# A change to a kernel

A Trainium2 kernel in Tile. Each change is traced through the code before it is run; then its result is given, and at the end why.

## The inputs

From the reference program:

~~~python
D_MODEL = 2048
BATCH = 1
SEQ = 512
DEPTH = 1
HEAD_DIM = 128
ROPE_THETA = 10000.0
BLOCK = 128
A_PATTERNS = ((128, 1), (512, 4), (2048, 16))
A_HEADS_PER_GROUP = 4
A_GROUPS = len(A_PATTERNS)
A_HEADS = A_HEADS_PER_GROUP * A_GROUPS
A_QKV = A_HEADS * HEAD_DIM
A_OUT = A_HEADS_PER_GROUP * HEAD_DIM
B_Q_HEADS = 8
B_KV_HEADS = 2
B_GROUP = B_Q_HEADS // B_KV_HEADS
B_WINDOW = 128
B_Q = B_Q_HEADS * HEAD_DIM
B_KV = B_KV_HEADS * HEAD_DIM
IN_COLS = 3 * A_QKV + B_Q + 2 * B_KV + 2 * D_MODEL
PEER_HEADS = 8
PEER_QDIM = 256
PEER_HALF = PEER_QDIM // 2
N_KEYS = 128
N_EXPERTS = N_KEYS * N_KEYS
PEER_TOPK = 16
PEER_CHUNK = 128
PLE_DIM = 256
LN_EPS = 1e-5
DN_ALPHA = (2 * DEPTH) ** 0.25
DN_BETA = (8 * DEPTH) ** -0.25
kernel_name = "hybrid_dilated_swa_peer_deepnorm"
_drawn_inputs = setup_inputs
def setup_inputs(seed: int = 0) -> dict:
    key = jax.random.key(seed)
    ks = jax.random.split(key, 18)
    f = jnp.float32
    def nrm(k, shape, scale):
        return jax.random.normal(k, shape, f) * scale
    return {
        "x": nrm(ks[0], (BATCH, SEQ, D_MODEL), 1.0),
        "p": nrm(ks[1], (DEPTH, BATCH, SEQ, PLE_DIM), 1.0),
        "w_in": nrm(ks[2], (DEPTH, D_MODEL, IN_COLS), D_MODEL ** -0.5),
        "sinks": nrm(ks[3], (DEPTH, B_Q_HEADS), 0.5),
        "w_branch_a": nrm(ks[4], (DEPTH, A_OUT, D_MODEL), A_OUT ** -0.5),
        "w_branch_b": nrm(ks[5], (DEPTH, B_Q, D_MODEL), B_Q ** -0.5),
        "w_out": nrm(ks[6], (DEPTH, D_MODEL, D_MODEL), DN_BETA * D_MODEL ** -0.5),
        "ln1_g": 1.0 + nrm(ks[7], (DEPTH, D_MODEL), 0.02),
        "ln1_b": nrm(ks[8], (DEPTH, D_MODEL), 0.02),
        "peer_wq": nrm(ks[9], (DEPTH, D_MODEL, PEER_HEADS * PEER_QDIM), D_MODEL ** -0.5),
        "peer_subkeys": nrm(ks[10], (DEPTH, PEER_HEADS, 2, N_KEYS, PEER_HALF), PEER_HALF ** -0.5),
        "peer_u": nrm(ks[11], (DEPTH, N_EXPERTS, D_MODEL), D_MODEL ** -0.5),
        "peer_v": nrm(ks[12], (DEPTH, N_EXPERTS, D_MODEL), DN_BETA * PEER_HEADS ** -0.5),
        "ple_gate": nrm(ks[13], (DEPTH, D_MODEL, D_MODEL), D_MODEL ** -0.5),
        "ple_proj": nrm(ks[14], (DEPTH, PLE_DIM, D_MODEL), DN_BETA * PLE_DIM ** -0.5),
        "ln2_g": 1.0 + nrm(ks[15], (DEPTH, D_MODEL), 0.02),
        "ln2_b": nrm(ks[16], (DEPTH, D_MODEL), 0.02),
    }
def setup_inputs(seed=0):
    import zlib
    import numpy as np
    out = dict(_drawn_inputs(seed))
    spreads = {}
    factors = {'sinks': 8.0, 'ln2_g': 2.748, 'ln2_b': 2.901}
    for name, (base, spread) in spreads.items():
        noise = np.random.default_rng([zlib.crc32(name.encode()), seed]).standard_normal(out[name].shape)
        drawn = base * np.exp(spread * noise) if base else spread * noise
        out[name] = __import__('jax').numpy.asarray(drawn.astype(out[name].dtype))
    for name, factor in factors.items():
        out[name] = (out[name] * factor).astype(out[name].dtype)
    return out
~~~

## The kernel

This version passes the check below. Parts that the changes do not touch are left out, as marked.

~~~python
import math
from contextlib import ExitStack
import concourse.bass as bass
import concourse.tile as tile
from concourse import mybir
from concourse.masks import make_identity
from concourse._compat import with_exitstack
F32 = mybir.dt.float32
F32R = mybir.dt.float32r
BF16 = mybir.dt.bfloat16
U32 = mybir.dt.uint32
AF = mybir.ActivationFunctionType
ALU = mybir.AluOpType
AX = mybir.AxisListType
PSUM = bass.MemoryType.PSUM
DRAM = bass.MemoryType.DRAM
P = 128
T = 512
# ... lines 19 to 26 stand in the diff
NEG = -3.0e38
GE = 8
HK = 128
@with_exitstack
def hybrid_layer(
    ctx: ExitStack,
    tc: tile.TileContext,
    xT: bass.AP,
    x: bass.AP,
    pT: bass.AP,
    w_z: bass.AP,
    w_v: bass.AP,
    rope: bass.AP,
    masks: bass.AP,
    sinks: bass.AP,
    w_br: bass.AP,
    w_out: bass.AP,
    ln1c: bass.AP,
    ln1: bass.AP,
    w_q: bass.AP,
    subk: bass.AP,
    iota: bass.AP,
    u_dense: bass.AP,
    u_rows: bass.AP,
    v_dense: bass.AP,
    v_rows: bass.AP,
    w_gate: bass.AP,
    w_proj: bass.AP,
    ln2: bass.AP,
    out: bass.AP,
):
    nc = tc.nc
    gp = ctx.enter_context(tc.tile_pool(name="gp", bufs=1))
    wp = ctx.enter_context(tc.tile_pool(name="wp", bufs=3))
    pp = ctx.enter_context(tc.tile_pool(name="pp", bufs=8, space=PSUM))
    dp = ctx.enter_context(tc.tile_pool(name="dp", bufs=1, space=DRAM))
    ident = gp.tile([P, P], F32, name="ident")
    make_identity(nc, ident)
    x_rows = x.rearrange("(n r) d -> r n d", r=NT)
    out_rows = out.rearrange("(n r) d -> r n d", r=NT)
    def bank(name, dt=F32):
        return pp.tile([P, 512], dt, tag="ps", name=name)
    last_lo = [None]
    def load_split(src, name, n=1024, eng=None):
        raw = wp.tile([P, 1024], F32, tag="raw", name=f"raw_{name}")
        nc.sync.dma_start(raw[:, :n], src)
        hi = wp.tile([P, 1024], F32R, tag="whi", name=f"whi_{name}")
        lo = wp.tile([P, 1024], F32R, tag="wlo", name=f"wlo_{name}")
        nc.scalar.activation(hi[:, :n], raw[:, :n], AF.Copy)
        last_lo[0] = (eng or nc.vector).tensor_sub(lo[:, :n], raw[:, :n], hi[:, :n])
        return hi, lo
    def mm3(ps, whi, wlo, mhi, mlo, start, stop, **kw):
        nc.tensor.matmul(ps, whi, mhi, start=start, stop=False, **kw)
        nc.tensor.matmul(ps, whi, mlo, start=False, stop=False, **kw)
        nc.tensor.matmul(ps, wlo, mhi, start=False, stop=stop, **kw)
    def slots(name):
# ... lines 83 to 97 stand in the diff
    wf = {}
    for u in range(KB // 2):
        raw = wp.tile([P, 1024], F32, tag="raw", name=f"raw_x{u}")
        nc.sync.dma_start(raw, xT[:, u * 1024:(u + 1) * 1024])
        if u % 4 == 0:
            for i in range(2):
                wf[i] = load_split(w_z[i][:, u * 256:u * 256 + 1024], f"first{i}_{u}")
        rv = raw.rearrange("p (k t) -> p k t", t=T)
        ks = slice(2 * u, 2 * u + 2)
        nc.scalar.activation(xs[0][:, ks, :], rv, AF.Copy)
        nc.vector.tensor_sub(xs[1][:, ks, :], rv, xs[0][:, ks, :])
        for i in range(2):
            hi, lo = wf[i]
            for kb in (2 * u, 2 * u + 1):
                s = slice((kb % 8) * P, (kb % 8 + 1) * P)
                mm3(first[i], hi[:, s], lo[:, s], xs[0][:, kb, :], xs[1][:, kb, :], kb == 0, kb == KB - 1)
    s1 = ctx.enter_context(ExitStack())
    op = s1.enter_context(tc.tile_pool(name="op", bufs=1))
    tp = s1.enter_context(tc.tile_pool(name="tp", bufs=17))
    sp = s1.enter_context(tc.tile_pool(name="sp", bufs=3))
    o_hi = op.tile([P, 12, T], F32R, name="o_hi")
    o_lo = op.tile([P, 12, T], F32R, name="o_lo")
    def t2k(name, dt=F32):
        return tp.tile([P, T], dt, tag="t2k", name=name)
    sa = ExitStack()
    ap_ = sa.enter_context(tc.tile_pool(name="ap", bufs=1))
    vp = sa.enter_context(tc.tile_pool(name="vp", bufs=2))
    rope_t = ap_.tile([P, 2, T], F32, name="rope_t")
# ... lines 126 to 137 left out
    def roped(cb, name, nat):
        ps = first[cb] if cb < 2 else column_block(w_z[cb], xs, name)
# ... lines 140 to 150 left out
    def transposed(blocks, name):
        ps = bank(f"pt_{name}")
        for i, b in enumerate(blocks):
            nc.tensor.transpose(ps[:, i * P:(i + 1) * P], b, ident)
        n = len(blocks) * P
        o = t2k(f"t_{name}")
        nc.scalar.activation(o[:, :n], ps[:, :n], AF.Copy)
        return o
    def store_o(ps, i, nat):
        hi, lo = o_hi[:, i, :], o_lo[:, i, :]
        if nat:
            hi, lo, src = natural(hi), natural(lo), natural_out(ps)
        else:
            src = ps
        nc.scalar.activation(hi, src, AF.Copy)
        nc.vector.tensor_sub(lo, src, hi)
    def score_max(o, s, mask, m):
        nc.vector.tensor_tensor_reduce(
            out=o, in0=s, in1=mask, scale=1.0, scalar=NEG, op0=ALU.add, op1=ALU.max, accum_out=m)
# ... lines 170 to 173 left out
    def a_v(j):
        vps = [bank(f"vps{j}_{tb}") for tb in range(NT)]
        for u in range(KB // 2):
            hi, lo = load_split(w_v[j][:, u * 768:(u + 1) * 768], f"v{j}_{u}", 768)
            for k in range(2):
                kb = 2 * u + k
                s = slice(k * 384, (k + 1) * 384)
                for tb in range(NT):
                    ts = slice(tb * P, (tb + 1) * P)
                    mm3(vps[tb][:, :384], xs[0][:, kb, ts], xs[1][:, kb, ts], hi[:, s], lo[:, s],
                        kb == 0, kb == KB - 1)
        v = vp.tile([P, NT, 384], F32, tag="v", name=f"v{j}")
        for tb in range(NT):
            nc.scalar.activation(v[:, tb, :], vps[tb][:, :384], AF.Copy)
        return v
    def a_scores(j, qk):
# ... lines 190 to 193 left out
        for r in range(NT):
            ps = bank(f"s{j}0{r}")
# ... lines 196 to 198 left out
            p0.append(o)
        for g in (1, 2):
            q, k = qk[g]
            ps = bank(f"s{j}{g}")
            o = t2k(f"p{j}{g}")
            for r in range(NT):
                c = slice(r * P, (r + 1) * P)
                nc.tensor.matmul(ps[:, c], q[:, c], k[:, c], start=True, stop=True)
            for r in range(NT):
                c = slice(r * P, (r + 1) * P)
                score_max(o[:, c], ps[:, c], m_g[g], m[:, g, r:r + 1])
            pr.append(o)
# ... lines 211 to 215 left out
        for r in range(NT):
            c = slice(r * P, (r + 1) * P)
            nc.scalar.activation(p0[r], p0[r], AF.Exp, bias=nm[:, r:r + 1], scale=SC,
                                 accum_out=l[:, 0, r:r + 1])
            for g in (1, 2):
                nc.scalar.activation(pr[g - 1][:, c], pr[g - 1][:, c], AF.Exp, bias=nm[:, r:r + 1],
                                     scale=SC, accum_out=l[:, g, r:r + 1])
# ... lines 223 to 226 left out
        for r in range(NT):
            c = slice(r * P, (r + 1) * P)
# ... lines 229 to 232 left out
    def a_out(j, v, p0, pr):
        po = bank(f"o{j}")
        for rk in range(NT):
            c = slice(rk * P, (rk + 1) * P)
            pt = transposed([p0[r][:, c] for r in range(NT)], f"{j}0{rk}")
            nc.tensor.matmul(po, v[:, rk, 0:P], pt, start=rk == 0, stop=False, skip_group_check=True)
        for g in (1, 2):
            pt = transposed([pr[g - 1][:, r * P:(r + 1) * P] for r in range(NT)], f"{j}{g}")
            for r in range(NT):
                c = slice(r * P, (r + 1) * P)
# ... lines 243 to 245 left out
    prev = None
    for j in range(4):
        qk = a_qk(j)
        if prev is not None:
            a_out(*prev)
        p0, pr = a_scores(j, qk)
        prev = (j, a_v(j), p0, pr)
    vb = vp.tile([P, NT, 384], F32, tag="v", name="vb")
    kbs = []
    for c in range(2):
        kbs.append(roped(24 + c, f"kb{c}", True))
    a_out(*prev)
    for c in range(2):
        ps = column_block(w_z[26 + c], xs, f"vb{c}")
        vt = t2k(f"vbt{c}")
        nc.scalar.activation(natural_out(vt), natural(ps), AF.Copy)
        pt = bank(f"pvb{c}")
        for tb in range(NT):
            nc.tensor.transpose(pt[:, tb * P:(tb + 1) * P], vt[:, tb * P:(tb + 1) * P], ident)
        nc.vector.tensor_copy(vb[:, :, c * P:(c + 1) * P], pt.rearrange("p (b d) -> p b d", d=P))
    def b_scores(h, q):
# ... lines 267 to 270 left out
        for half in range(2):
            ps = bank(f"sb{h}_{half}")
            o = t2k(f"pb{h}_{half}")
            for i in range(2):
                tb = 2 * half + i
                lo = 128 if tb == 0 else 0
                cs = slice(i * 256 + lo, i * 256 + 256)
                nc.tensor.matmul(ps[:, cs], q[:, tb * P:(tb + 1) * P],
                                 k[:, (tb - 1) * P + lo:(tb + 1) * P], start=True, stop=True)
            for i in range(2):
                tb = 2 * half + i
                lo = 128 if tb == 0 else 0
                cs = slice(i * 256 + lo, i * 256 + 256)
                score_max(o[:, cs], ps[:, cs], m_b[:, lo:256], m[:, tb:tb + 1])
            pr.append(o)
        nm = sp.tile([P, NT], F32, tag="bnm", name=f"bnm{h}")
        nc.vector.tensor_scalar(nm, m, SC, sink_t[:, h:h + 1], op0=ALU.mult, op1=ALU.max)
        e = sp.tile([P, NT], F32, tag="be", name=f"be{h}")
        nc.scalar.activation(e, nm, AF.Exp, bias=sink_t[:, h:h + 1], scale=-1.0)
        nc.vector.tensor_scalar_mul(nm, nm, -1.0)
        l = sp.tile([P, NT], F32, tag="bl", name=f"bl{h}")
        for tb in range(NT):
            lo = 128 if tb == 0 else 0
            cs = slice((tb % 2) * 256 + lo, (tb % 2) * 256 + 256)
            a = pr[tb // 2][:, cs]
            nc.scalar.activation(a, a, AF.Exp, bias=nm[:, tb:tb + 1], scale=SC, accum_out=l[:, tb:tb + 1])
        nc.vector.tensor_add(l, l, e)
        nc.vector.reciprocal(l, l)
        for tb in range(NT):
            lo = 128 if tb == 0 else 0
            cs = slice((tb % 2) * 256 + lo, (tb % 2) * 256 + 256)
            a = pr[tb // 2][:, cs]
            nc.vector.tensor_scalar_mul(a, a, l[:, tb:tb + 1])
        return pr
    def b_out(h, pr):
# ... lines 306 to 309 left out
        po = bank(f"ob{h}")
        vs = slice(c * P, (c + 1) * P)
        for tb in range(NT):
            cs = slice(tb * P, (tb + 1) * P)
            nc.tensor.matmul(po[:, cs], vb[:, tb, vs], pc[:, cs], start=tb == 0, stop=False,
                             skip_group_check=True)
        for tb in range(1, NT):
            cs = slice(tb * P, (tb + 1) * P)
            nc.tensor.matmul(po[:, cs], vb[:, tb - 1, vs], pv[:, (tb - 1) * P:tb * P], start=False,
# ... lines 319 to 322 left out
    for h in range(8):
        if h < 7:
            qs.append(roped(29 + h, f"qb{h + 1}", True))
        prs.append(b_scores(h, qs[h]))
        if h:
            b_out(h - 1, prs[h - 1])
    def gates(cb):
        r = []
        for i in range(2):
            ps = column_block(w_z[36 + 2 * cb + i], xs, f"g{cb}_{i}")
            g = t2k(f"g{cb}_{i}")
            nc.scalar.activation(g, ps, AF.Sigmoid)
            r.append(g)
# ... lines 336 to 339 left out
    sa.close()
    mp = s1.enter_context(tc.tile_pool(name="mp", bufs=11))
    def branch(cb, g):
        psa = bank(f"ba{cb}")
        psb = bank(f"bb{cb}")
        for u, n in ((0, 6), (6, 6)):
            hi, lo = load_split(w_br[cb][:, u * P:(u + n) * P], f"br{cb}_{u}", n * P)
            for k in range(n):
                kb = u + k
                s = slice(k * P, (k + 1) * P)
                ps = psa if kb < 4 else psb
                mm3(ps, hi[:, s], lo[:, s], o_hi[:, kb, :], o_lo[:, kb, :], kb in (0, 4), kb in (3, 11))
        m = mp.tile([P, T], F32, tag="mg", name=f"mg{cb}") if cb < 11 else t2k(f"mg{cb}")
# ... lines 353 to 356 left out
    merged = []
    for cb in range(KB):
        if cb + AHEAD < KB:
            pend.append(gates(cb + AHEAD))
        merged.append(branch(cb, pend[cb]))
    ms = slots("m")
    for cb in range(KB):
        nc.scalar.activation(ms[0][:, cb, :], merged[cb], AF.Copy)
        nc.vector.tensor_sub(ms[1][:, cb, :], merged[cb], ms[0][:, cb, :])
    s1.close()
# ... lines 367 to 386 stand in the diff
    nc.scalar.dma_start(lnb, ln1.partition_broadcast(P))
    st = yp.tile([P, NT, 4, 6], F32, name="st")
    mv = yp.tile([P, NT, 3], F32, name="mv")
    hs = ms
    def norm_stats(st_, mv_):
        nc.vector.bn_aggr(mv_[:, 0:2], st_)
        nc.vector.tensor_scalar_add(mv_[:, 1:2], mv_[:, 1:2], EPS)
        nc.scalar.activation(mv_[:, 1:2], mv_[:, 1:2], AF.Sqrt)
        nc.vector.reciprocal(mv_[:, 1:2], mv_[:, 1:2])
    def mix_unit(half, c, u):
        return load_split(w_out[c][:, u * 1024:(u + 1) * 1024], f"wo{half}_{c}_{u}")
    ahead = {}
    def mix(half):
        tbs = (2 * half, 2 * half + 1)
        for c in range(4):
            ps = {tb: bank(f"wo{c}_{tb}") for tb in tbs}
            cs = slice(c * 512, (c + 1) * 512)
            for u in range(KB // 2):
                hi, lo = ahead.pop((half, c, u)) if (half, c, u) in ahead else mix_unit(half, c, u)
                for k in range(2):
                    kb = 2 * u + k
                    s = slice(k * 512, (k + 1) * 512)
                    for tb in tbs:
                        ts = slice(tb * P, (tb + 1) * P)
                        mm3(ps[tb], ms[0][:, kb, ts], ms[1][:, kb, ts], hi[:, s], lo[:, s],
                            kb == 0, kb == KB - 1)
                yield
            if half == 0 and c == 3:
                for u in range(2):
                    ahead[1, 0, u] = mix_unit(1, 0, u)
# ... lines 417 to 441 stand in the diff
            nc.scalar.activation(hs[0][:, kb, hc], t, AF.Copy)
# ... lines 443 to 450 stand in the diff
        pass
    rest = mix(1)
    for _ in range(4):
        next(rest)
    norm1(0)
# ... lines 456 to 485 stand in the diff
    ti = kp.tile([P, NT, 16, 16], U32, name="ti")
# ... lines 487 to 513 stand in the diff
        nc.vector.tensor_copy(tf.rearrange("p h c j -> p (h c) j"), ti[:, tb, 4 * p:4 * p + 4, :])
        bc = k2.tile([P, 2, 32], U32, tag="bc", name=f"bc{tb}_{p}")
        bif = bi[:, tb, 2 * p:2 * p + 2, :].rearrange("p h k -> p (h k)")
        nc.vector.tensor_single_scalar(bc[:, 0, :], bif, 4, op=ALU.logical_shift_right)
        nc.vector.tensor_single_scalar(bc[:, 1, :], bif, 15, op=ALU.bitwise_and)
        bcf = k2.tile([P, 2, 32], F32, tag="bcf", name=f"bcf{tb}_{p}")
        nc.vector.tensor_copy(bcf, bc)
        for half in range(2):
            oh = k2.tile([P, 2, 16, 16], F32, tag="oh", name=f"oh{tb}_{p}_{half}")
            o3 = oh.rearrange("p h k j -> p (h k) j")
            nc.vector.tensor_tensor(
                o3, bcf[:, half, :].unsqueeze(2).to_broadcast([P, 32, 16]),
                io[:, 0:16].unsqueeze(1).to_broadcast([P, 32, 16]), op=ALU.is_equal)
# ... lines 527 to 544 stand in the diff
        den = k2.tile([P, 8], F32, tag="den", name=f"den{tb}")
        nc.vector.tensor_reduce(out=den, in_=g3, op=ALU.add, axis=AX.X)
# ... lines 547 to 563 stand in the diff
                o1 = k3.tile([P, 4, P], F32, tag="o1", name=f"o1_{tb}_{t0}", bufs=4)
                for t1 in range(4):
                    eng = nc.gpsimd if t1 % 2 else nc.vector
                    eng.tensor_scalar(o1[:, t1, :], io, tt[:, 0, t0 + t1:t0 + t1 + 1], None, op0=ALU.is_equal)
                on_act = t4 % 2 == 0
                if on_act:
                    eq = k3.tile([P, 4, P], F32, tag="eq", name=f"eq{tb}_{t0}", bufs=2)
                    nc.vector.tensor_tensor(
                        eq, tt[:, 1, t0:t0 + 4].unsqueeze(2).to_broadcast([P, 4, P]),
                        io.unsqueeze(1).to_broadcast([P, 4, P]), op=ALU.is_equal)
                for t1 in range(4):
                    t = t0 + t1
                    o2 = k3.tile([P, P], F32, tag="o2", name=f"o2_{tb}_{t}", bufs=8)
                    if on_act:
                        nc.scalar.activation(o2, eq[:, t1, :], AF.Copy, scale=tt[:, 2, t:t + 1])
                    else:
                        nc.vector.tensor_scalar(o2, io, tt[:, 1, t:t + 1], tt[:, 2, t:t + 1],
                                                op0=ALU.is_equal, op1=ALU.mult)
# ... lines 582 to 595 stand in the diff
                    for tb in range(NT):
                        ts = slice(tb * P, (tb + 1) * P)
                        mm3(ps[tb], hs[0][:, kb, ts], hs[1][:, kb, ts], hi[:, s], lo[:, s],
# ... lines 599 to 610 stand in the diff
                nc.gpsimd.dma_start(base[tb][:, cs], sg)
            yield
    units = ple_units()
# ... lines 614 to 670 stand in the diff
        v = mv2[:, lo:hi, 1]
        nc.vector.tensor_scalar_add(v, v, EPS)
        nc.scalar.activation(v, v, AF.Sqrt)
# ... lines 674 to 692 stand in the diff
            i2 = g * GE + e
            if e == 0:
                gt = ap2.tile([P, NB, GE, 16], F32, tag="gt", name=f"gl{i2}", bufs=1)
                nc.scalar.dma_start(gt.rearrange("p b i t -> p b (i t)"), gd[g])
            ps = bank(f"hp{i2}")
            for u in range(2):
                hi, lo = load_split(u_dense[i2][:, u * 1024:(u + 1) * 1024], f"u{i2}_{u}")
# ... lines 700 to 706 stand in the diff
            a3 = a.rearrange("p (b t) -> p b t", t=16)
            nc.vector.tensor_mul(a3, a3, gt[:, :, e, :])
            h = ap2.tile([P, TD], F32R, tag="ah", name=f"ah{i2}", bufs=GE + 2)
            l = ap2.tile([P, TD], F32R, tag="al", name=f"al{i2}", bufs=GE + 2)
            nc.scalar.activation(h, a, AF.Copy)
            nc.vector.tensor_sub(l, a, h)
            a_hi.append(h)
            a_lo.append(l)
            gather_steps()
        if g == NG - 1:
            lng = gp.tile([P, 2, D], F32, tag="slot_lo", name="lng")
# ... lines 718 to 725 stand in the diff
                ws.append(load_split(v_dense[(g * 8 + c) * 2 + u], f"vd{g}_{c}_{u}"))
            for b in range(2):
                db = c * 2 + b
                ps = bank(f"vp{g}_{db}")
                for e in range(GE):
                    hi, lo = ws[e // 4]
                    o = (e % 4) * 256 + b * P
                    s = slice(o, o + P)
                    mm3(ps[:, :TD], hi[:, s], lo[:, s], a_hi[e], a_lo[e], e == 0, e == GE - 1)
                if g == 0:
                    nc.vector.tensor_copy(acc[:, db, :], ps[:, :TD])
                else:
                    nc.vector.tensor_add(acc[:, db, :], acc[:, db, :], ps[:, :TD])
# ... lines 739 to 762 stand in the diff
    nc.vector.max(vals[:, 0:8], a)
    nc.vector.max_index(idx[:, 0:8], vals[:, 0:8], a)
    nc.vector.match_replace(a, vals[:, 0:8], a, NEG)
    nc.vector.max(vals[:, 8:16], a)
    nc.vector.max_index(idx[:, 8:16], vals[:, 8:16], a)
def _layout(inp):
    import numpy as np
    c = np.ascontiguousarray
    g = {k: np.asarray(v) for k, v in inp.items()}
    x = g["x"][0]
    n = np.arange(T)
    perm = (n % P) * NT + n // P
    a = {}
    def moving(m):
        k = m.shape[0] // P
        return c(m.reshape(k, P, m.shape[1]).transpose(1, 0, 2).reshape(P, -1))
    def blocks(m, cols):
        k = m.shape[0] // P
        b = m.shape[1] // cols
        return c(m.reshape(k, P, b, cols).transpose(2, 1, 0, 3).reshape(b, P, k * cols))
    a["xT"] = moving(c(x[perm].T))
    a["x"] = c(x)
    a["pT"] = moving(c(g["p"][0, 0][perm].T))
# ... lines 786 to 790 left out
    kb, vb, qb = 3 * 1536 + 1024, 3 * 1536 + 1280, 3 * 1536
    order += [kb, kb + P, vb, vb + P] + [qb + h * P for h in range(8)]
    ga = 3 * 1536 + 1536
    for b in range(KB):
        order += [ga + b * P, ga + D + b * P]
    wb = w.reshape(KB, P, -1, P)
    a["w_z"] = c(wb[:, :, [o // P for o in order], :].transpose(2, 1, 0, 3).reshape(len(order), P, D))
    va = w[:, 3072:4608].reshape(D, 3, 4, P).transpose(0, 2, 1, 3).reshape(D, 1536)
# ... lines 799 to 807 left out
    for i in range(7):
        d = 4 * (q - k) - (i - 3)
        ms.append((d >= 0) & (d <= 128))
    ms.append(k <= q)
    ms.append((k <= q) & ((q - k) % 4 == 0))
    pos = (np.arange(P) % 32) * 4 + np.arange(P) // 32
    pq, pk = pos[:, None], pos[None, :]
    ms.append(pk > pq)
    ms.append(pk <= pq)
# ... lines 817 to 821 left out
    a["ln1c"] = c(ln1.reshape(2, KB, P).transpose(2, 0, 1))
    a["ln1"] = c(ln1)
    a["w_q"] = blocks(g["peer_wq"][0], P)
# ... lines 825 to 827 left out
    a["u_dense"] = c(u.reshape(P, P, KB, P).transpose(1, 3, 2, 0).reshape(P, P, D))
    a["u_rows"] = c(u)
    v = g["peer_v"][0]
    a["v_dense"] = c(v.reshape(P, P // GE, 2, 4, 8, 256).transpose(1, 4, 2, 0, 3, 5).reshape(-1, P, 1024))
    a["v_rows"] = c(v)
    a["w_gate"] = blocks(g["ple_gate"][0], 512)
    a["w_proj"] = blocks(g["ple_proj"][0], 512)
    a["ln2"] = c(np.stack([g["ln2_g"][0], g["ln2_b"][0]]))
    return a
_INS = ["xT", "x", "pT", "w_z", "w_v", "rope", "masks", "sinks", "w_br", "w_out", "ln1c", "ln1", "w_q", "subk",
        "iota", "u_dense", "u_rows", "v_dense", "v_rows", "w_gate", "w_proj", "ln2"]
def kernel(**inputs):
# ... lines 840 to 845 left out
    for name in _INS:
        arrays[f"in_{name}"] = a[name]
        args.append(nc.dram_tensor(f"in_{name}", a[name].shape, mybir.dt.from_np(a[name].dtype),
                                   kind="ExternalInput").ap())
    args.append(nc.dram_tensor("out_0", (T, D), F32, kind="ExternalOutput").ap())
# ... lines 851 to 853 left out
    return r.results[0]["out_0"].reshape(1, T, D)
~~~

## The check

Each version is built for the chip and then run in the instruction-level simulator with its race detector on. The run must end, and the outputs must be finite and agree with the reference within bounds. A version can fail by a data race, a semaphore race, a deadlock, NaN or inf, wrong values, a read of memory that it has not written, or a refusal by the build. The simulator fills memory that was never written with NaN and refuses most reads of bytes that still belong to an earlier tile. Tile gives a tile its slot at its first write; tiles of one tag take their slots in the order in which the code first writes them, while other ready work may be reordered; a deadlock over slots is found when the kernel is built.

## Change 1, to the kernel above

~~~diff
--- before.py
+++ after.py
@@ -19,8 +19,11 @@
 D = 2048
 KB = D // P
 NT = T // P
-TD = T - P
+GX = 64
+T0 = P + GX
+TD = T - T0
 NB = TD // 16
+HG = P + P * GX // P
 SC = 128.0 ** -0.5
 ALPHA = 2.0 ** 0.25
 EPS = 1e-5
@@ -83,15 +86,17 @@
         hi = gp.tile([P, KB, T], F32R, tag="slot_hi", name=f"{name}_hi")
         lo = gp.tile([P, KB, T], F32R, tag="slot_lo", name=f"{name}_lo")
         return hi, lo
-    def column_block(src, act, name, nk=KB, eng=None, pre=()):
+    def column_block(src, act, name, nk=KB, eng=None, pre=(), ts=slice(0, T)):
         ps = bank(f"ps_{name}")
+        cols = ts.stop - ts.start
         for u in range(0, nk, 8):
             n = min(8, nk - u)
             hi, lo = pre[u // 8] if pre else load_split(src[:, u * P:(u + n) * P], f"{name}_{u}", n * P, eng)
             for k in range(n):
                 kb = u + k
                 s = slice(k * P, (k + 1) * P)
-                mm3(ps, hi[:, s], lo[:, s], act[0][:, kb, :], act[1][:, kb, :], kb == 0, kb == nk - 1)
+                mm3(ps[:, :cols], hi[:, s], lo[:, s], act[0][:, kb, ts], act[1][:, kb, ts],
+                    kb == 0, kb == nk - 1)
         return ps
     xs = slots("x")
     first = [bank("ps_first0"), bank("ps_first1")]
@@ -367,20 +372,20 @@
     s2 = ctx.enter_context(ExitStack())
     h1d = dp.tile([NT, P, D], F32, name="h1d")
     base = dp.tile([NT, P, D], F32, name="base")
-    projd = dp.tile([NT, P, D], F32, name="projd")
     gd = dp.tile([P // GE, P, NB, GE * 16], F32, name="gd")
-    lg = gp.tile([P, HK], F32, name="h1g_gate")
-    eidx = gp.tile([P, HK], U32, name="eidx")
-    act = gp.tile([P, HK], F32, name="act")
+    lg = gp.tile([P, HG], F32, name="h1g_gate")
+    eidx = gp.tile([P, HG], U32, name="eidx")
+    act = gp.tile([P, HG], F32, name="act")
     hp = s2.enter_context(tc.tile_pool(name="hp", bufs=1))
-    h1g = hp.tile([P, D], F32, tag="h1g", name="h1g")
+    rp = s2.enter_context(tc.tile_pool(name="rp", bufs=2))
     s4 = ExitStack()
     kp = s4.enter_context(tc.tile_pool(name="kp", bufs=1))
-    qp = s4.enter_context(tc.tile_pool(name="qp", bufs=2))
     s3 = ExitStack()
     yp = s3.enter_context(tc.tile_pool(name="yp", bufs=1))
     xp = s3.enter_context(tc.tile_pool(name="xp", bufs=3))
-    y = yp.tile([P, NT, D], F32, name="y")
+    h1g = hp.tile([P, D], F32, tag="h1g", name="h1g")
+    y = [h1g, hp.tile([P, D], F32, tag="h1x", name="y1"),
+         yp.tile([P, D], F32, name="y2"), yp.tile([P, D], F32, name="y3")]
     lnc = yp.tile([P, 2, KB], F32, name="lnc")
     nc.scalar.dma_start(lnc, ln1c)
     lnb = yp.tile([P, 2, D], F32, name="lnb")
@@ -417,25 +422,25 @@
             for tb in tbs:
                 xr = xp.tile([P, 512], F32, tag="xr", name=f"xr{c}_{tb}")
                 nc.scalar.dma_start(xr, x_rows[tb][:, cs])
-                nc.vector.scalar_tensor_tensor(y[:, tb, cs], xr, ALPHA, ps[tb], op0=ALU.mult, op1=ALU.add)
-                nc.vector.bn_stats(st[:, tb, c, :], y[:, tb, cs])
+                nc.vector.scalar_tensor_tensor(y[tb][:, cs], xr, ALPHA, ps[tb], op0=ALU.mult, op1=ALU.add)
+                nc.vector.bn_stats(st[:, tb, c, :], y[tb][:, cs])
     def norm1(half):
         for tb in (2 * half, 2 * half + 1):
             norm_stats(st[:, tb, :, :].rearrange("p a b -> p (a b)"), mv[:, tb, :])
             if tb % 2 == 0:
-                nc.vector.tensor_scalar(y[:, tb, :], y[:, tb, :], mv[:, tb, 0:1], mv[:, tb, 1:2],
+                nc.vector.tensor_scalar(y[tb], y[tb], mv[:, tb, 0:1], mv[:, tb, 1:2],
                                         op0=ALU.subtract, op1=ALU.mult)
             else:
                 nc.vector.scalar_tensor_tensor(mv[:, tb, 2:3], mv[:, tb, 0:1], -1.0, mv[:, tb, 1:2],
                                                op0=ALU.mult, op1=ALU.mult)
-                nc.scalar.activation(y[:, tb, :], y[:, tb, :], AF.Identity, bias=mv[:, tb, 2:3],
+                nc.scalar.activation(y[tb], y[tb], AF.Identity, bias=mv[:, tb, 2:3],
                                      scale=mv[:, tb, 1:2])
         hc = slice(half * 256, (half + 1) * 256)
         for kb in range(KB):
             ps = bank(f"ht{half}_{kb}")
             for i in range(2):
                 nc.tensor.transpose(ps[:, i * P:(i + 1) * P],
-                                    y[:, 2 * half + i, kb * P:(kb + 1) * P], ident)
+                                    y[2 * half + i][:, kb * P:(kb + 1) * P], ident)
             t = xp.tile([P, 256], F32, tag="ht", name=f"ht{half}_{kb}")
             nc.vector.tensor_scalar(t, ps[:, 0:256], lnc[:, 0, kb:kb + 1], lnc[:, 1, kb:kb + 1],
                                     op0=ALU.mult, op1=ALU.add)
@@ -443,8 +448,8 @@
             nc.vector.tensor_sub(hs[1][:, kb, hc], t, hs[0][:, kb, hc])
     def spread(half):
         for tb in (2 * half, 2 * half + 1):
-            o = h1g if tb == 0 else y[:, tb, :]
-            nc.gpsimd.tensor_mul(o, y[:, tb, :], lnb[:, 0, :])
+            o = y[tb]
+            nc.gpsimd.tensor_mul(o, o, lnb[:, 0, :])
             nc.gpsimd.tensor_add(o, o, lnb[:, 1, :])
             nc.gpsimd.dma_start(h1d[tb], o)
     for _ in mix(0):
@@ -456,30 +461,24 @@
     spread(0)
     for _ in rest:
         pass
-    pj_hi = yp.tile([P, 2, T], F32R, name="pj_hi")
-    pj_lo = yp.tile([P, 2, T], F32R, name="pj_lo")
+    pre_q = [load_split(w_q[0][:, u * 1024:(u + 1) * 1024], f"wq0_{u}") for u in range(2)]
+    norm1(1)
+    spread(1)
+    s3.close()
+    h1x = hp.tile([P, D], F32, tag="h1x", name="h1x")
+    for i in range(2):
+        nc.scalar.dma_start(h1x[i * GX:(i + 1) * GX, :], h1d[1][0:GX, :])
+    ep = s4.enter_context(tc.tile_pool(name="ep", bufs=2))
+    pj_hi = ep.tile([P, 2, T], F32R, name="pj_hi", bufs=1)
+    pj_lo = ep.tile([P, 2, T], F32R, name="pj_lo", bufs=1)
+    sq = ExitStack()
+    qp = sq.enter_context(tc.tile_pool(name="qp", bufs=2))
+    k2 = sq.enter_context(tc.tile_pool(name="k2", bufs=2))
     raw = wp.tile([P, 1024], F32, tag="raw", name="raw_p")
     nc.sync.dma_start(raw, pT)
     rv = raw.rearrange("p (k t) -> p k t", t=T)
     nc.scalar.activation(pj_hi, rv, AF.Copy)
     nc.vector.tensor_sub(pj_lo, rv, pj_hi)
-    for c in range(4):
-        phi, plo = load_split(w_proj[c], f"pj{c}")
-        for tb in range(NT):
-            ts = slice(tb * P, (tb + 1) * P)
-            pj = bank(f"pj{c}_{tb}")
-            for k in range(2):
-                s = slice(k * 512, (k + 1) * 512)
-                mm3(pj, pj_hi[:, k, ts], pj_lo[:, k, ts], phi[:, s], plo[:, s], k == 0, k == 1)
-            o = xp.tile([P, 512], F32, tag="pj", name=f"pjs{c}_{tb}")
-            nc.scalar.activation(o, pj, AF.Copy)
-            nc.gpsimd.dma_start(projd[tb][:, c * 512:(c + 1) * 512], o)
-    pre_q = [load_split(w_q[0][:, u * 1024:(u + 1) * 1024], f"wq0_{u}") for u in range(2)]
-    norm1(1)
-    spread(1)
-    s3.close()
-    k2 = s4.enter_context(tc.tile_pool(name="k2", bufs=2))
-    k3 = s4.enter_context(tc.tile_pool(name="k3", bufs=3))
     io = kp.tile([P, P], F32, name="io")
     nc.scalar.dma_start(io, iota)
     tv = kp.tile([P, NT, 16, 16], F32, name="tv")
@@ -487,27 +486,28 @@
     ix = kp.tile([P, 2, NT, HK], F32, name="ix")
     bv = kp.tile([P, NT, 8, 16], F32, name="bv")
     bi = kp.tile([P, NT, 8, 16], U32, name="bi")
-    def key_scores(hc, q):
-        sk = qp.tile([P, P], F32, tag="sk", name=f"sk{hc}")
+    def key_scores(half, hc, q):
+        tbs = (2 * half, 2 * half + 1)
+        sk = qp.tile([P, P], F32, tag="sk", name=f"sk{half}_{hc}")
         nc.scalar.dma_start(sk, subk[hc])
-        pss = bank(f"pss{hc}")
-        for tb in range(NT):
-            c = slice(tb * P, (tb + 1) * P)
+        pss = bank(f"pss{half}_{hc}")
+        for i in range(2):
+            c = slice(i * P, (i + 1) * P)
             nc.tensor.matmul(pss[:, c], q[:, c], sk, start=True, stop=True)
-        s = qp.tile([P, T], F32, tag="s", name=f"s{hc}")
-        nc.scalar.activation(s, pss, AF.Copy)
-        for tb in range(NT):
-            top16(nc, s[:, tb * P:(tb + 1) * P], tv[:, tb, hc, :], ti[:, tb, hc, :])
+        s = qp.tile([P, 2 * P], F32, tag="s", name=f"s{half}_{hc}")
+        nc.scalar.activation(s, pss[:, :2 * P], AF.Copy)
+        for i, tb in enumerate(tbs):
+            top16(nc, s[:, i * P:(i + 1) * P], tv[:, tb, hc, :], ti[:, tb, hc, :])
         if hc % 2:
             h = hc // 2
-            for tb in range(NT):
+            for tb in tbs:
                 cand = k2.tile([P, 16, 16], F32, tag="cand", name=f"cand{tb}_{h}")
                 nc.vector.tensor_tensor(
                     cand, tv[:, tb, 2 * h, :].unsqueeze(2).to_broadcast([P, 16, 16]),
                     tv[:, tb, 2 * h + 1, :].unsqueeze(1).to_broadcast([P, 16, 16]), op=ALU.add)
                 top16(nc, cand.rearrange("p a b -> p (a b)"), bv[:, tb, h, :], bi[:, tb, h, :])
         if hc % 4 == 3:
-            for tb in range(NT):
+            for tb in tbs:
                 lookup(tb, hc // 4)
     def lookup(tb, p):
         tf = k2.tile([P, 2, 2, 16], F32, tag="tf", name=f"tf{tb}_{p}")
@@ -527,18 +527,8 @@
             nc.vector.tensor_tensor(oh, oh, tf[:, :, half, :].unsqueeze(2).to_broadcast([P, 2, 16, 16]),
                                     op=ALU.mult)
             nc.vector.tensor_reduce(out=ix[:, half, tb, 32 * p:32 * p + 32], in_=o3, op=ALU.add, axis=AX.X)
-    prev = None
-    for hc in range(16):
-        ps = column_block(w_q[hc], hs, f"wq{hc}", eng=nc.gpsimd if hc >= 3 else None,
-                          pre=pre_q if hc == 0 else ())
-        q = qp.tile([P, T], F32, tag="q", name=f"q{hc}")
-        nc.scalar.activation(q, ps, AF.Copy)
-        if prev is not None:
-            key_scores(*prev)
-        prev = (hc, q)
     def experts(tb):
-        fill(2)
-        gt = lg if tb == 0 else k2.tile([P, HK], F32, tag="gt", name=f"gt{tb}", bufs=3)
+        gt = kp.tile([P, HK], F32, name=f"gt{tb}") if tb else lg[:, 0:HK]
         g3 = gt.rearrange("p (h k) -> p h k", k=16)
         nc.vector.tensor_tensor(g3, bv[:, tb], bv[:, tb, :, 0:1].to_broadcast([P, 8, 16]), op=ALU.subtract)
         nc.scalar.activation(gt, gt, AF.Exp)
@@ -547,17 +537,70 @@
         nc.vector.reciprocal(den, den)
         nc.vector.tensor_mul(g3, g3, den.unsqueeze(2).to_broadcast([P, 8, 16]))
         return ix[:, 0, tb, :], ix[:, 1, tb, :], gt
+    state = {}
+    def gather(k, table, name):
+        row = rp.tile([P, D], F32, tag="row", name=name)
+        nc.gpsimd.indirect_dma_start(out=row, out_offset=None, in_=table,
+                                     in_offset=bass.IndirectOffsetOnAxis(ap=eidx[:, k:k + 1], axis=0))
+        return row
+    def gather_step(n):
+        if n < HG:
+            row = gather(n, u_rows, f"ur{n}")
+            nc.vector.scalar_tensor_tensor(row, row, 1.0, h1g if n < HK else h1x, op0=ALU.mult, op1=ALU.mult,
+                                           accum_out=act[:, n:n + 1])
+            return
+        if n == HG:
+            nc.scalar.activation(act, act, AF.Gelu)
+            nc.vector.tensor_mul(act, act, lg)
+            a0 = hp.tile([P, D], F32, tag="h1g", name="accg")
+            nc.gpsimd.dma_start(a0, base[0])
+            ax = hp.tile([P, D], F32, tag="h1x", name="accx")
+            nc.gpsimd.memset(ax[GX:P, :], 0.0)
+            nc.gpsimd.dma_start(ax[0:GX, :], base[1][0:GX, :])
+            state["acc"] = (a0, ax)
+        k = n - HG
+        row = gather(k, v_rows, f"vr{k}")
+        o = state["acc"][k >= HK]
+        nc.vector.scalar_tensor_tensor(o, row, act[:, k:k + 1], o, op0=ALU.mult, op1=ALU.add)
+    steps = [0, 0]
+    def gather_to(n):
+        while steps[1] < min(n, 2 * HG):
+            with tc.issue_after(last_lo[0].ins):
+                gather_step(steps[1])
+            steps[1] += 1
+    picks = {}
+    def half_keys(half, early):
+        prev = None
+        for hc in range(16):
+            ps = column_block(w_q[hc], hs, f"wq{half}_{hc}",
+                              eng=nc.gpsimd if hc >= 3 or half else None,
+                              pre=pre_q if not half and hc == 0 else (),
+                              ts=slice(half * 2 * P, (half + 1) * 2 * P))
+            q = qp.tile([P, 2 * P], F32, tag="q", name=f"q{half}_{hc}")
+            nc.scalar.activation(q, ps[:, :2 * P], AF.Copy)
+            if prev is not None:
+                key_scores(half, *prev)
+            prev = (hc, q)
+            if early:
+                gather_to(steps[1] + early)
+        if half:
+            fill(2)
+        key_scores(half, *prev)
+        for tb in (2 * half, 2 * half + 1):
+            picks[tb] = experts(tb)
     gdw = gd.rearrange("g p b i -> p g b i")
     def dense_gates(tb):
         i1, i2, gt = picks[tb]
         ps = bank(f"pit{tb}")
         for i, a in enumerate((i1, i2, gt)):
             nc.tensor.transpose(ps[:, i * P:(i + 1) * P], a, ident)
-        tt = k2.tile([P, 3, P], F32, tag="tt", name=f"tt{tb}")
+        tt = k3.tile([P, 3, P], F32, tag="tt", name=f"tt{tb}", bufs=2)
         nc.vector.tensor_copy(tt, ps[:, 0:384].rearrange("p (a t) -> p a t", t=P))
-        for b in range(8):
+        for b in range(GX // 16 if tb == 1 else 0, 8):
             fill(1 if (tb * 8 + b) % 4 else 0)
-            sg = k2.tile([P, P, 16], F32, tag="sg", name=f"sg{tb}_{b}")
+            if (tb * 8 + b) % 2:
+                gather_to(steps[1] + 3)
+            sg = k3.tile([P, P, 16], F32, tag="sg", name=f"sg{tb}_{b}", bufs=2)
             for t4 in range(4):
                 ps = bank(f"pg{tb}_{b}_{t4}")
                 t0 = b * 16 + t4 * 4
@@ -582,14 +625,13 @@
                     nc.tensor.matmul(ps[:, t1 * P:(t1 + 1) * P], o1[:, t1, :], o2, start=True, stop=True)
                 nc.scalar.activation(sg[:, :, t4 * 4:(t4 + 1) * 4].rearrange("p i t -> p t i"),
                                      ps.rearrange("p (t i) -> p t i", i=P), AF.Copy)
-            nc.sync.dma_start(gdw[:, :, (tb - 1) * 8 + b, :], sg.rearrange("p (g i) t -> p g (i t)", i=GE))
+            nc.sync.dma_start(gdw[:, :, tb * 8 + b - T0 // 16, :], sg.rearrange("p (g i) t -> p g (i t)", i=GE))
     def ple_units():
         for c in range(4):
             cs = slice(c * 512, (c + 1) * 512)
             ps = [bank(f"pg{c}_{tb}") for tb in range(NT)]
             for u in range(KB // 2):
-                hi, lo = load_split(w_gate[c][:, u * 1024:(u + 1) * 1024], f"pg{c}_{u}",
-                                    eng=nc.gpsimd if c * 8 + u < 32 else None)
+                hi, lo = load_split(w_gate[c][:, u * 1024:(u + 1) * 1024], f"pg{c}_{u}", eng=nc.gpsimd)
                 for k in range(2):
                     kb = 2 * u + k
                     s = slice(k * 512, (k + 1) * 512)
@@ -599,12 +641,16 @@
                             kb == 0, kb == KB - 1)
                 if u < KB // 2 - 1:
                     yield
+            phi, plo = load_split(w_proj[c], f"pj{c}")
             for tb in range(NT):
-                hr = k2.tile([P, 512], F32, tag="hr", name=f"hr{c}_{tb}")
+                ts = slice(tb * P, (tb + 1) * P)
+                pj = bank(f"pj{c}_{tb}")
+                for k in range(2):
+                    s = slice(k * 512, (k + 1) * 512)
+                    mm3(pj, pj_hi[:, k, ts], pj_lo[:, k, ts], phi[:, s], plo[:, s], k == 0, k == 1)
+                hr = ep.tile([P, 512], F32, tag="hr", name=f"hr{c}_{tb}")
                 nc.sync.dma_start(hr, h1d[tb][:, cs])
-                pj = k2.tile([P, 512], F32, tag="pj", name=f"pjr{c}_{tb}")
-                nc.sync.dma_start(pj, projd[tb][:, cs])
-                sg = k2.tile([P, 512], F32, tag="psg", name=f"psg{c}_{tb}", bufs=4)
+                sg = ep.tile([P, 512], F32, tag="psg", name=f"psg{c}_{tb}")
                 nc.scalar.activation(sg, ps[tb], AF.Sigmoid)
                 nc.vector.tensor_mul(sg, pj, sg)
                 nc.vector.scalar_tensor_tensor(sg, hr, ALPHA, sg, op0=ALU.mult, op1=ALU.add)
@@ -614,57 +660,36 @@
     def fill(n):
         for _ in range(n):
             next(units, None)
-    fill(2)
-    key_scores(*prev)
-    fill(1)
-    picks = [experts(0)]
-    ef = k2.tile([P, HK], F32, tag="ef", name="ef")
-    nc.vector.scalar_tensor_tensor(ef, picks[0][0], 128.0, picks[0][1], op0=ALU.mult, op1=ALU.add)
-    nc.vector.tensor_copy(eidx, ef)
-    for tb in range(1, NT):
-        picks.append(experts(tb))
+    half_keys(0, 0)
+    ef = k2.tile([P, 2, HK], F32, tag="ef", name="ef", bufs=1)
+    for tb in range(2):
+        nc.vector.scalar_tensor_tensor(ef[:, tb, :], picks[tb][0], 128.0, picks[tb][1], op0=ALU.mult, op1=ALU.add)
+    nc.vector.tensor_copy(eidx[:, 0:HK], ef[:, 0, :])
+    for i in range(P // GX):
+        ps_, ks = slice(i * GX, (i + 1) * GX), slice(i * GX, (i + 1) * GX)
+        nc.vector.tensor_copy(eidx[ps_, HK:HG], ef[0:GX, 1, ks])
+        nc.vector.tensor_copy(lg[ps_, HK:HG], picks[1][2][0:GX, ks])
+    half_keys(1, 2)
+    sq.close()
+    k3 = s4.enter_context(tc.tile_pool(name="k3", bufs=3))
     for tb in range(1, NT):
         dense_gates(tb)
     fill(32)
     s4.close()
     accp = s2.enter_context(tc.tile_pool(name="accp", bufs=1))
-    rp = s2.enter_context(tc.tile_pool(name="rp", bufs=2))
     acc = accp.tile([P, KB, TD], F32, name="acc")
     s5 = ExitStack()
     ap2 = s5.enter_context(tc.tile_pool(name="ap2", bufs=2))
-    def gather(k, table, name):
-        row = rp.tile([P, D], F32, tag="row", name=name)
-        nc.gpsimd.indirect_dma_start(out=row, out_offset=None, in_=table,
-                                     in_offset=bass.IndirectOffsetOnAxis(ap=eidx[:, k:k + 1], axis=0))
-        return row
-    state = {}
-    def gather_step(n):
-        if n < HK:
-            row = gather(n, u_rows, f"ur{n}")
-            nc.vector.scalar_tensor_tensor(row, row, 1.0, h1g, op0=ALU.mult, op1=ALU.mult,
-                                           accum_out=act[:, n:n + 1])
-            return
-        if n == HK:
-            nc.scalar.activation(act, act, AF.Gelu)
-            nc.vector.tensor_mul(act, act, lg)
-            state["acc"] = hp.tile([P, D], F32, tag="h1g", name="accg")
-            nc.gpsimd.dma_start(state["acc"], base[0])
-        k = n - HK
-        row = gather(k, v_rows, f"vr{k}")
-        nc.vector.scalar_tensor_tensor(state["acc"], row, act[:, k:k + 1], state["acc"],
-                                       op0=ALU.mult, op1=ALU.add)
     NG = P // GE
-    steps = [0, 0]
+    calls = [0, steps[1]]
     def gather_steps():
-        steps[0] += 1
-        while steps[1] < min(2 * HK, steps[0] * 2 * HK // (NG * 16 - 16)):
-            with tc.issue_after(last_lo[0].ins):
-                gather_step(steps[1])
-            steps[1] += 1
+        calls[0] += 1
+        gather_to(calls[1] + calls[0] * (2 * HG - calls[1]) // (NG * 16 - 16))
     lng = None
-    st2 = accp.tile([P, NT, 4, 6], F32, name="st2")
-    mv2 = accp.tile([P, NT, 3], F32, name="mv2")
+    st2 = accp.tile([P, NT + 1, 4, 6], F32, name="st2")
+    mv2 = accp.tile([P, NT + 1, 3], F32, name="mv2")
     z = {}
+    span = {1: (GX, P), 2: (0, P), 3: (0, P)}
     def stats2(lo, hi):
         for tb in range(lo, hi):
             nc.vector.bn_aggr(mv2[:, tb, 0:2], st2[:, tb, :, :].rearrange("p a b -> p (a b)"))
@@ -674,19 +699,20 @@
         nc.vector.reciprocal(v, v)
         return nc.vector.scalar_tensor_tensor(mv2[:, lo:hi, 2], mv2[:, lo:hi, 0], -1.0, v,
                                               op0=ALU.mult, op1=ALU.mult)
-    def finish(zt, tb, c, n, shared):
+    def finish(zt, st, dst, c, n, shared):
         cs = slice(c, c + n)
         o = zt[:, cs]
+        k = o.shape[0]
         if shared:
-            nc.scalar.activation(o, o, AF.Identity, bias=mv2[:, tb, 2:3], scale=mv2[:, tb, 1:2])
-            nc.vector.tensor_mul(o, o, lng[:, 0, cs])
-            nc.gpsimd.tensor_add(o, o, lng[:, 1, cs])
+            nc.scalar.activation(o, o, AF.Identity, bias=mv2[:k, st, 2:3], scale=mv2[:k, st, 1:2])
+            nc.vector.tensor_mul(o, o, lng[:k, 0, cs])
+            nc.gpsimd.tensor_add(o, o, lng[:k, 1, cs])
         else:
-            nc.vector.scalar_tensor_tensor(o, o, mv2[:, tb, 0:1], lng[:, 0, cs],
+            nc.vector.scalar_tensor_tensor(o, o, mv2[:k, st, 0:1], lng[:k, 0, cs],
                                            op0=ALU.subtract, op1=ALU.mult)
-            nc.vector.scalar_tensor_tensor(o, o, mv2[:, tb, 1:2], lng[:, 1, cs],
+            nc.vector.scalar_tensor_tensor(o, o, mv2[:k, st, 1:2], lng[:k, 1, cs],
                                            op0=ALU.mult, op1=ALU.add)
-        nc.sync.dma_start(out_rows[tb][:, cs], o)
+        nc.sync.dma_start(dst[:, cs], o)
     for g in range(NG):
         a_hi, a_lo = [], []
         for e in range(GE):
@@ -700,7 +726,7 @@
                 for k in range(8):
                     kb = u * 8 + k
                     s = slice(k * P, (k + 1) * P)
-                    mm3(ps[:, :TD], hi[:, s], lo[:, s], hs[0][:, kb, P:T], hs[1][:, kb, P:T],
+                    mm3(ps[:, :TD], hi[:, s], lo[:, s], hs[0][:, kb, T0:T], hs[1][:, kb, T0:T],
                         kb == 0, kb == KB - 1)
             a = ap2.tile([P, TD], F32, tag="a", name=f"a{i2}")
             nc.scalar.activation(a, ps[:, :TD], AF.Gelu)
@@ -718,8 +744,9 @@
             nc.sync.dma_start(lng, ln2.partition_broadcast(P))
             zs = gp.tile([P, NT - 1, D], F32, tag="slot_hi", name="zs")
             for tb in range(1, NT):
-                z[tb] = zs[:, tb - 1, :]
-                nc.sync.dma_start(z[tb], base[tb])
+                lo_, hi_ = span[tb]
+                z[tb] = zs[0:hi_ - lo_, tb - 1, :]
+                nc.sync.dma_start(z[tb], base[tb][lo_:hi_, :])
         for c in range(8):
             ws = []
             for u in range(GE // 4):
@@ -739,24 +766,32 @@
             if g == NG - 1 and c % 2:
                 for tb in range(1, NT):
                     ps = bank(f"zt{tb}_{c}")
+                    lo_, hi_ = span[tb]
+                    k = hi_ - lo_
                     for i in range(4):
-                        nc.tensor.transpose(ps[:, i * P:(i + 1) * P],
-                                            acc[:, 2 * c - 2 + i, (tb - 1) * P:tb * P], ident)
+                        nc.tensor.transpose(ps[:k, i * P:(i + 1) * P],
+                                            acc[:, 2 * c - 2 + i, tb * P + lo_ - T0:tb * P + hi_ - T0], ident)
                     cs = slice(c // 2 * 512, c // 2 * 512 + 512)
-                    nc.vector.tensor_add(z[tb][:, cs], z[tb][:, cs], ps)
-                    nc.vector.bn_stats(st2[:, tb, c // 2, :], z[tb][:, cs])
+                    nc.vector.tensor_add(z[tb][:, cs], z[tb][:, cs], ps[:k, :])
+                    nc.vector.bn_stats(st2[:k, tb, c // 2, :], z[tb][:, cs])
             gather_steps()
         if g == NG - 1:
-            for c in range(4):
-                nc.vector.bn_stats(st2[:, 0, c, :], state["acc"][:, c * 512:(c + 1) * 512])
-            stats2(0, 1)
-            finish(state["acc"], 0, 0, D, False)
+            a0, ax = state["acc"]
+            up = rp.tile([P, D], F32, tag="row", name="up")
+            nc.sync.dma_start(up[0:GX, :], ax[GX:P, :])
+            nc.vector.tensor_add(ax[0:GX, :], ax[0:GX, :], up[0:GX, :])
+            for st, zt, dst in ((0, a0, out_rows[0]), (NT, ax[0:GX, :], out_rows[1][0:GX, :])):
+                for c in range(4):
+                    nc.vector.bn_stats(st2[:zt.shape[0], st, c, :], zt[:, c * 512:(c + 1) * 512])
+                stats2(st, st + 1)
+                finish(zt, st, dst, 0, D, False)
     ready = stats2(1, NT)
     with tc.issue_after(ready.ins):
         for n in (0, 1024):
             for tb in range(1, NT):
                 for c in (0, 512):
-                    finish(z[tb], tb, n + c, 512, c == 0)
+                    lo_, hi_ = span[tb]
+                    finish(z[tb], tb, out_rows[tb][lo_:hi_, :], n + c, 512, c == 0)
     s5.close()
     s2.close()
 def top16(nc, a, vals, idx):
~~~

### Trace

1. The hunks in order.
 - Constants: `GX = 64`, `T0 = 192`, `TD = 320`, `NB = 20`, `HG = 128 + 64 = 192`.
 - `column_block` gains `ts`, so it fills only the first `cols` columns of its bank.
 - `projd` goes. `lg`, `eidx` and `act` widen to 192 columns. `rp` opens early. `y` becomes four tiles, two of them in `hp` (tags `h1g`, `h1x`).
 - `norm1` and `spread` work in place on `y[tb]`.
 - The projection moves into `ple_units`. `h1x` is loaded from `h1d[1]`. Pools `qp`, `k2` are reordered, and `ep` is opened.
 - `key_scores` works by halves. `experts` writes `gt` into `kp` or `lg[:, 0:HK]`.
 - The gather code moves up and covers `HG` columns. `dense_gates` starts at block 4 of `tb` 1 and uses `k3`.
 - `st2` and `mv2` gain a fifth row. `finish` takes partition counts. `z[1]` has 64 partitions.
 - The last group's transposes, statistics and outputs work on `span`.

2. Dense column indices. `tb*8 + b - T0 // 16`: the first trip, tb=1 b=4, gives 0; tb=2 b=0 gives 4; the last, tb=3 b=7, gives 19, and `NB` is 20. The slice of `acc`, `tb*P + lo_ - T0 : tb*P + hi_ - T0`, gives 0:64, 64:192 and 192:320. `hs[0][:, kb, T0:T]` is 320 columns. These agree.

3. Split-block gather indices. `eidx[ps_, HK:HG]` for i=0 takes `ef[0:64, 1, 0:64]` into partitions 0..63; i=1 takes `ef[0:64, 1, 64:128]` into 64..127. The matching `lg` copies use the same slices, and `h1x` holds `h1d[1][0:64]` on both halves. Column 128 is therefore pick 0 on the lower half and pick 64 on the upper. Each copy has one SBUF tensor input, so it cannot be the first instruction of the two-input quadrant hazard in the Trainium skill's VectorE page, and no Vector instruction in this kernel has two SBUF tensor inputs that start in different quadrants. `eidx[:, 0:HK]` and `lg[:, 0:HK]` are written by the other copy and by `experts(0)`. All 192 columns are written before `half_keys(1, 2)` starts gathering.

4. Does `hp` recycle `h1g` or `h1x` too early? `y1` has readers in `norm1(0)`, `spread(0)` and its DMA to `h1d[1]`; `h1x`, of the same tag, is first written by a DMA that reads `h1d[1]`, which follows them. `accg` and `accx` come at n = 192. Early gathers number 16·2 = 32 plus 3 for each odd block: two in tb 1 and four each in tb 2 and 3, so 30. That is 62, below 192, so `accg` is written after the dense phase, when `fill(32)` has stored all of `base`. No cycle is seen here.

5. Space in the dense phase, from the printed tiles.
 - gp: 512 + 2·32768 + 3·768 = 68352. wp: 36864. hp and rp: 32768. Running total 137984.
 - kp: 512 + 3·4096 + 2·2048 + 3·512 = 18432.
 - ep: 2·4096 + 2·2048 + 2·2048 = 16384.
 - k3: sg 16384, o1 8192, eq 4096, o2 4096, tt 3072, so 35840.
 - The total is 208640 bytes. The usable space, 224 KiB less the 16 KiB scratch on the skill's SBUF page, is about 208 KiB, or about 212,800 bytes. It fits by about 4,200 bytes as printed.

6. Pool nesting. `s4` holds kp; `s3` (yp, xp) closes before `ep` opens; `sq` (qp, k2) closes before `k3` opens; `s4.close()` then ends k3, ep and kp. The order is last in, first out. `ef` and `den` in k2 are last used before `sq.close()`; `picks` lie in kp (`ix`, `gt{tb}`) and `lg`, which survive.

7. PSUM. `ple_units` holds four `ps` banks and now takes four `pj` banks one after another while `ps[tb]` are released by the sigmoids. Eight banks serve, as each `pj` group is complete before its `tensor_mul`, which has one PSUM input. In `key_scores` two closed groups use disjoint columns of `pss`; the second `first_mm` clears bits, not the first group's data. `pss[:, :2 * P]` and `ps[:, :2 * P]` read only written columns.

8. Order of `pre_q`: two splits held in wp out of three slots, and `raw_p` takes a raw slot only. `half_keys(0, 0)` consumes both at hc = 0. No deadlock follows.

9. Accumulator for the split block. `ax[GX:P]` is zeroed, `ax[0:GX]` loaded from `base[1][0:64]`; all 128 rows are written before the first `k >= HK` step. `up[0:GX]` is written by DMA and only `up[0:GX]` is read. The step schedule reaches 2·192 after NG·16 − 16 calls, before the final use of `state["acc"]`.

10. Statistics rows. Who writes all of `st2`? Writers:
 - `nc.vector.bn_stats(st2[:k, tb, c // 2, :], z[tb][:, cs])`, with k = 64 for tb = 1 and 128 for tb = 2, 3.
 - `nc.vector.bn_stats(st2[:zt.shape[0], st, c, :], ...)`, with 128 partitions for st = 0 and 64 for st = NT = 4.
 So partitions 64..127 of rows 1 and 4 are written by nothing. No memset of `st2` stands between its `tile()` call and the end, and that stretch is printed whole.

11. Who reads them? `nc.vector.bn_aggr(mv2[:, tb, 0:2], st2[:, tb, :, :].rearrange("p a b -> p (a b)"))` in `stats2` is unchanged and takes all 128 partitions. In the last group, `stats2(0, 1)` is whole. Next `stats2(4, 5)` reads 64 partitions of row 4 that were never written. Later `stats2(1, NT)` does the same with row 1.

12. What lies in those bytes? accp opens where kp and ep stood. `acc` takes 16·320·4 = 20480 bytes; if pools stack in code order, `st2` begins at 137984 + 20480 = 158464, inside the old `pj_hi` (156416 to 160512). The bytes then belong to an earlier tile and the read is refused. Were they never written, they would be NaN, but still an unwritten read. `finish` uses only `mv2[:k, ...]`, so results would not be touched, but the read itself breaks the check.

13. Remaining operands. `finish` slices `lng[:k]` and `mv2[:k]` from partition 0, alike. The transposes write `ps[:k, ...]` with 64 or 128 rows, and `tensor_add` reads `ps[:k, :]`. These close.

14. Forecast. No earlier fault was found in space, slots, banks or indices. The full-partition `bn_aggr` over half-written `st2` rows occurs on every schedule, at row 4 or row 1, whichever is ready first. The failure expected is a read of memory that `st2`'s own tile never wrote.

Verdict before the run: it reads memory that it has not written, or goes out of bounds (chance of passing: 4 in 100).

### Result

The version read memory that it had not written, or went out of bounds.

~~~text
RuntimeError: Attempt to read data for sbuf tensor st2_15212 (id: 2220) accessed memory that's potentially conflicting with
  - pj_hi_8939 (line 472, id: 1143)
~~~

## Trying a fix

Steps 10 to 12 found this. The message's `st2` is the five-row statistics tile; rows 1 and 4 lack partitions 64..127, which `bn_aggr` reads. The bytes still belong to `pj_hi`, line 472 being that tile's. A fill before the statistics covers both rows and keeps `mv2` whole.

~~~diff
--- before.py
+++ after.py
@@ -688,4 +688,5 @@
     lng = None
     st2 = accp.tile([P, NT + 1, 4, 6], F32, name="st2")
+    nc.vector.memset(st2, 1.0)
     mv2 = accp.tile([P, NT + 1, 3], F32, name="mv2")
     z = {}
~~~

The memset writes every partition of all five rows before `bn_stats` replaces the live parts, so both `stats2` calls read owned bytes. The value 1.0 avoids zero counts and keeps the unused variances finite. `finish` never reads them. No space is added; the memset merely takes the slot earlier and waits for the old readers. The risk left is a hidden value fault in the split block or its last outputs. Chance of passing: 88 in 100.

The patched version passed the check.

The pass confirms that the unwritten partitions 64 to 127 of rows 1 and 4 of `st2` were the fault and that nothing behind it fails the check; the patched version was not run on a chip. The memset cures it: each byte that `bn_aggr` reads now has a writer. The choice of 1.0 over 0.0 was not tested. By the code, the memset changes no value that reaches the outputs; it only gives the unused lanes defined contents. Narrowing `bn_aggr` in `stats2`, with `mv2` filled, is another place to mend.

## Why change 1 failed

The rule that decides the case, that most reads of bytes still belonging to an earlier tile are refused, comes from the check's text and the message. Before the change each of the four rows of `st2` was written on all 128 partitions, so the full-partition read in `stats2` was covered.

On a chip the stale values would reach only partitions 64 to 127 of `mv2`. `finish` reads `mv2[:k, ...]` with k = 64 there, and the statistics are per partition, so by the code the output would be unharmed (not run).

The trace in hindsight. Steps 10 to 12 decided it, and they hold. The placement in step 12 rested on the assumption that pools stack in code order; the message confirms the overlap, not the addresses.

Recounted: 68352 + 36864 + 32768 = 137984; adding 18432, 16384 and 35840 gives 208640, which is about 4,200 below about 212,800. Early gathers: 32 + 3·(2 + 4 + 4) = 62.

The patched version keeps the printed pools, split-block gather and PSUM use, so the doubts in steps 3 to 9 close for the simulator; nothing there is settled for the chip.

To carry over. When a change lets a tile's rows be written on fewer partitions, check every unchanged reader of that tile, here `bn_aggr` over `st2`, for a full-partition slice, and then the readers of its output.
